# A change to a kernel

A Trainium2 kernel in Tile. Each change is traced through the code before it is run; then its result is given, and at the end why.

## The inputs

From the reference program:

~~~python
D_MODEL = 1024
BATCH = 1
SEQ = 1024
DEPTH = 1
GRID_W = 64
CTX_LEN = 256
H_A = 8
KV_A = 2
G_A = H_A // KV_A
DH_A = 64
WINDOW = 128
BLOCK = 128
BAND = BLOCK + 2 * WINDOW
H_B = 8
NOPE_B = 64
ROPE_B = 32
V_B = 64
Q_RANK = 384
KV_RANK = 256
MLA_SCALE = (NOPE_B + ROPE_B) ** -0.5
W_QA = H_A * DH_A
W_KA = KV_A * DH_A
W_VA = KV_A * DH_A
IN_WIDTHS = (W_QA, W_KA, W_VA, Q_RANK, KV_RANK, ROPE_B)
IN_DIM = sum(IN_WIDTHS)
SPLIT_POINTS = tuple(int(v) for v in np.cumsum(IN_WIDTHS)[:-1])
MIX_DIM = H_A * DH_A + H_B * V_B
N_EXPERTS = 16
CAP_FACTOR = 2
D_FF = 512
ROPE_BASE = 10000.0
EPS = 1e-6
kernel_name = "hybrid_swa_mla_ec_moe_dit"
_drawn_inputs = setup_inputs
def setup_inputs(seed: int = 0) -> dict:
    key = jax.random.key(seed)
    ks = jax.random.split(key, 20)
    f32 = jnp.float32
    L = DEPTH
    def nrm(k, shape, scale):
        return jax.random.normal(k, shape, f32) * scale
    return {
        "x": nrm(ks[0], (BATCH, SEQ, D_MODEL), 1.0),
        "c": nrm(ks[1], (BATCH, D_MODEL), 1.0),
        "ctx": nrm(ks[2], (BATCH, CTX_LEN, D_MODEL), 1.0),
        "c_ctx": nrm(ks[3], (D_MODEL,), 1.0),
        "w_mod": nrm(ks[4], (L, D_MODEL, 6 * D_MODEL), 0.5 * D_MODEL ** -0.5),
        "b_mod": nrm(ks[5], (L, 6 * D_MODEL), 0.01),
        "norm_attn": 1.0 + nrm(ks[6], (L, D_MODEL), 0.02),
        "norm_ffn": 1.0 + nrm(ks[7], (L, D_MODEL), 0.02),
        "w_in": nrm(ks[8], (L, D_MODEL, IN_DIM), D_MODEL ** -0.5),
        "sink": nrm(ks[9], (L, H_A), 0.5),
        "q_norm": 1.0 + nrm(ks[10], (L, Q_RANK), 0.02),
        "kv_norm": 1.0 + nrm(ks[11], (L, KV_RANK), 0.02),
        "w_q_up": nrm(ks[12], (L, Q_RANK, H_B * (NOPE_B + ROPE_B)), Q_RANK ** -0.5),
        "w_kv_up": nrm(ks[13], (L, KV_RANK, H_B * (NOPE_B + V_B)), KV_RANK ** -0.5),
        "w_out": nrm(ks[14], (L, MIX_DIM, D_MODEL), MIX_DIM ** -0.5),
        "w_router": nrm(ks[15], (L, D_MODEL, N_EXPERTS), D_MODEL ** -0.5),
        "w_gate": nrm(ks[16], (L, N_EXPERTS, D_MODEL, D_FF), D_MODEL ** -0.5),
        "w_up": nrm(ks[17], (L, N_EXPERTS, D_MODEL, D_FF), D_MODEL ** -0.5),
        "w_down": nrm(ks[18], (L, N_EXPERTS, D_FF, D_MODEL), D_FF ** -0.5),
        "norm_final": 1.0 + nrm(ks[19], (D_MODEL,), 0.02),
    }
def setup_inputs(seed=0):
    import zlib
    import numpy as np
    out = dict(_drawn_inputs(seed))
    spreads = {}
    factors = {'ctx': 3.433,
     'b_mod': 8.0,
     'norm_attn': 8.0,
     'norm_ffn': 8.0,
     'sink': 8.0,
     'q_norm': 8.0,
     'kv_norm': 8.0,
     'w_q_up': 3.516,
     'norm_final': 2.836}
    for name, (base, spread) in spreads.items():
        noise = np.random.default_rng([zlib.crc32(name.encode()), seed]).standard_normal(out[name].shape)
        drawn = base * np.exp(spread * noise) if base else spread * noise
        out[name] = __import__('jax').numpy.asarray(drawn.astype(out[name].dtype))
    for name, factor in factors.items():
        out[name] = (out[name] * factor).astype(out[name].dtype)
    return out
~~~

## The kernel

This version passes the check below. Parts that the changes do not touch are left out, as marked.

~~~python
from contextlib import ExitStack
import numpy as np
import concourse.bass as bass
import concourse.tile as tile
from concourse import mybir
from concourse._compat import with_exitstack
from concourse.masks import make_identity
F32 = mybir.dt.float32
F32R = mybir.dt.float32r
BF = mybir.dt.bfloat16
I32 = mybir.dt.int32
AF = mybir.ActivationFunctionType
OP = mybir.AluOpType
AX = mybir.AxisListType
PSUM = bass.MemoryType.PSUM
DRAM = bass.MemoryType.DRAM
D = 1024
S = 1024
CL = 256
NT = 8
NCT = 2
NK = NT + NCT
WIN = 1440
HA = 8
HB = 8
SC_A = 0.125
SC_B = 96 ** -0.5
NE = 16
# ... lines 29 to 32 left out
def f32(ap):
    return ap.bitcast(F32)
# ... lines 35 to 37 left out
def tile_backbone(ctx: ExitStack, tc, x, c, ctxt, c_ctx, w_mod, b_mod, norm_attn, norm_ffn, w_in,
# ... lines 39 to 47 left out
    class Pool:
        def __init__(self, name, side="left", space=None):
            kw = dict(name=name, bufs=1, side=side, reuse_waits="tile")
            if space is not None:
                kw["space"] = space
            self.g = tc.tile_pool(**kw)
            self.p = self.g.__enter__()
        def tile(self, shape, dt, name, bufs=1, tag=None):
            return self.p.tile(shape, dt, name=name, tag=tag or name, bufs=bufs)
        def close(self):
            self.g.__exit__(None, None, None)
# ... lines 59 to 62 left out
    def copy(eng, o, i, scale=None):
        if eng is act:
            if scale is None:
                act.activation(o, i, AF.Copy)
            else:
                act.activation(o, i, AF.Copy, scale=scale)
        else:
            eng.tensor_copy(o, i)
# ... lines 71 to 76 left out
    mixd = [dram.tile([D, 512], F32, f"mixd{i}") for i in range(2)]
    rcd = dram.tile([HA + HB, S], F32, "rcd")
    mrd = dram.tile([1, 2 * D], F32, "mrd")
    modd = dram.tile([4, D], F32, "modd")
    con = Pool("con")
    ident = con.tile([128, 128], F32, "ident")
    make_identity(nc, ident)
    identb = con.tile([128, 128], BF, "identb")
    dve.tensor_copy(identb, ident)
    vc = con.tile([128, 21], F32, "vc")
    cs = con.tile([128, 2, 8], F32, "cs")
    vr = con.tile([21, 128], F32, "vr")
    nc.sync.dma_start(out=vr[0:8], in_=c.rearrange("b (k p) -> (b k) p", p=128))
    nc.sync.dma_start(out=vr[8:16], in_=c_ctx.rearrange("(k p) -> k p", p=128))
    nc.sync.dma_start(out=vr[16:19], in_=q_norm.rearrange("l (k p) -> (l k) p", p=128))
# ... lines 92 to 98 stand in the diff
    pool.memset(neghalf, -0.5)
    def rstd_of(p, ss, n):
        r = p.tile([128, 1], F32, "rstd", bufs=4)
        pool.tensor_scalar(r, ss, 1.0 / n, EPS, op0=OP.mult, op1=OP.add)
        pool.tensor_tensor(out=r, in0=r, in1=neghalf, op=OP.pow)
# ... lines 104 to 109 left out
    p1a = Pool("p1a", side="right")
    p1c = Pool("p1c", side="right")
    cq = p1c.tile([128, NT, 384], F32, "cq")
    ra = p1c.tile([128, NT, 128], F32, "ra")
    qa = p1a.tile([128, NT, 512], F32, "qa")
    ka = p1a.tile([128, NK, 128], F32, "ka")
    va = p1a.tile([128, NK, 128], F32, "va")
    mq = p1a.tile([128, 3, 128], F32, "mq")
    mlr = p1b.tile([128, 2, 128], BF, "mlr")
    ph1 = Pool("ph1")
    shb = ph1.tile([128, D], F32, "shb")
    scb = ph1.tile([128, D], F32, "scb")
    ph1b = Pool("ph1b")
    wmp = Pool("wmp", side="right")
    psa = Pool("psa", space=PSUM)
    def bank(tag, shape=(128, 512)):
        return psa.tile(list(shape), F32, tag, bufs={"s": 3, "x": 2, "m": 3}[tag])
# ... lines 127 to 150 left out
        src = xr[t * 128:(t + 1) * 128] if t < NT else cr[(t - NT) * 128:(t - NT + 1) * 128]
# ... lines 152 to 159 left out
        act.activation(sjunk, xt, AF.Square, accum_out=ss)
# ... lines 161 to 192 left out
    def front(t, hs=None):
# ... lines 194 to 196 left out
        for sl in (slice(0, D),) if hs is None else [slice(512 * i, 512 * i + 512) for i in hs]:
# ... lines 198 to 203 left out
        hh, hl = hb[:, 0], hb[:, 1]
# ... lines 205 to 213 left out
        t1 = ph1b.tile([128, 512], F32, "rt1")[:, :nh * w]
# ... lines 215 to 226 left out
    ORDER = (0, 1, 2, 3, 4, 5, 6, 8, 9, 7)
# ... lines 228 to 248 left out
        pl = ph1b if lat and t != ORDER[-1] else p1b
        kt = t + NCT if lat else t - NT
        pk = ps[1] if lat else ps[0]
# ... lines 252 to 254 left out
        def first():
            act.activation(va[:, kt], pk[:, 128:256], AF.Copy)
            junk = ph1b.tile([128, 512], F32, "rt1") if lat else cjunk
            ss = pl.tile([128, 4], F32, "ss2", bufs=2)
            act.activation(junk[:, 0:256], pz[:, o:o + 256], AF.Square, accum_out=ss[:, 0:1])
            rs.append(rstd_of(pl, ss[:, 0:1], 256))
            if lat:
                act.activation(junk[:, 0:256], pk[:, 256:512], AF.Square, accum_out=ss[:, 1:2])
                act.activation(junk[:, 256:384], pz[:, 0:128], AF.Square, accum_out=ss[:, 2:3])
                pool.tensor_add(ss[:, 3:4], ss[:, 1:2], ss[:, 2:3])
                rs.append(rstd_of(pl, ss[:, 3:4], 384))
            else:
                act.activation(ka[:, kt], pk[:, 0:128], AF.Copy)
                act.activation(kr[:, kt], pz[:, 256:288], AF.Copy)
# ... lines 269 to 273 left out
        def ropes():
            if lat:
                rope(ka[:, kt].rearrange("p (h w) -> p h w", w=64),
                     pk[:, 0:128].rearrange("p (h w) -> p h w", w=64), ra[:, t], 64, 2, dve)
                rope(kr[:, kt].rearrange("p (h w) -> p h w", w=32),
                     pz[:, 384:416].rearrange("p (h w) -> p h w", w=32), rb[:, t], 32, 1, dve)
                rope(qa[:, t].rearrange("p (h w) -> p h w", w=64),
                     ps[0].rearrange("p (h w) -> p h w", w=64), ra[:, t], 64, 8, pool)
# ... lines 282 to 289 left out
    def win_split(k):
# ... lines 291 to 296 left out
        wil.append(l_)
    def late_consts():
        pool.memset(mq, 0.0)
        pool.affine_select(out=mq[:, 0], in_=mq[:, 0], pattern=[[1, 128]], compare_op=OP.is_ge, fill=NEG,
                           base=0, channel_multiplier=-1)
        pool.affine_select(out=mq[:, 2], in_=mq[:, 2], pattern=[[-1, 128]], compare_op=OP.is_ge, fill=NEG,
# ... lines 303 to 309 stand in the diff
    win_load(2)
    win_load(3)
    stats(0)
    mod_finish()
    wmp.close()
# ... lines 315 to 324 left out
    EV = {}
# ... lines 326 to 366 left out
    EV[1] = evac(1, ps01[1])
# ... lines 368 to 373 left out
    def swap():
        nc.sync.dma_start(out=scb, in_=mrd[0:1, D:].to_broadcast([128, D]))
        nc.sync.dma_start(out=shb, in_=mrd[0:1, 0:D].to_broadcast([128, D]))
    wqf = []
    def q_load():
        for k in range(3):
# ... lines 380 to 387 stand in the diff
    cq0 = []
    macc1 = ph1b.tile([128, 512], F32, "macc1")
    mbrow = qa[0:1, NT - 1, :]
# ... lines 391 to 416 left out
    def step(t, k):
# ... lines 418 to 425 left out
        if i + 1 == NK and k >= 5:
            cq0.append(cq_pe(0, k - 5))
    for t in ORDER[2:]:
        ps = proj((t,), lambda k, pss, t=t: step(t, k))[0]
        EV[t] = evac(t, ps)
    phw.close()
# ... lines 432 to 441 stand in the diff
        dve.scalar_tensor_tensor(cql[:, k, sl], pt, vc[:, 16 + k:17 + k], f32(cqh[:, k, sl]),
# ... lines 443 to 467 stand in the diff
            nc.sync.dma_start(out=r, in_=rcd[hh:hh + 1].to_broadcast([64, S]))
            st["r"] = r
        def s2():
            for hf in range(2):
                sl = slice(512 * hf, 512 * hf + 512)
                pool.tensor_mul(ou[0:64, sl], ou[0:64, sl], st["r"][:, sl])
# ... lines 474 to 491 stand in the diff
        def s1():
            pt = FB_[0]((64, 512))
            for j in range(4):
# ... lines 495 to 501 stand in the diff
            self.at = {}
            self.u = 0
        def add(self, u, f):
            self.at.setdefault(u, []).append(f)
        def run(self, units, emit_s, emit_pv, la):
            n = len(units)
            st = {}
            for u in range(n + la):
                self.u = u
                for f in self.at.pop(u, []):
                    f()
                if u < n:
                    st[u] = emit_s(u, units[u])
                if 1 <= u <= n:
                    st[u - 1][2]()
                if u >= la:
                    emit_pv(u - la, units[u - la], st.pop(u - la))
# ... lines 519 to 646 stand in the diff
                          start=(k == 0 and m == 0), stop=(k == 2 and m == 2))
        d3 = qb[:, t, g * 384:(g + 1) * 384].rearrange("p (h w) -> p h w", w=96)
        act.activation(d3, pq[:, :384].rearrange("p (h w) -> p h w", w=96), AF.Copy)
        r3 = d3[:, :, 64:96]
        t1 = ph2.tile([128, 4, 32], F32, "t1", bufs=2)
        t2 = ph2.tile([128, 4, 32], F32, "t2", bufs=2)
        pool.tensor_mul(t1, r3, rb[:, t, None, 0:32].to_broadcast([128, 4, 32]))
        v5 = lambda a: a.rearrange("p h (a c n) -> p h a c n", a=2, c=2)
        sn = rb[:, t, 32:64].rearrange("p (a c n) -> p a c n", a=2, c=2)
        for cc in range(2):
# ... lines 657 to 687 stand in the diff
            for j in range(2):
                pool.memset(macc[j], 0.0)
# ... lines 690 to 704 left out
        for k in range(8):
            R.add(u0 + du * k, lambda k=k: load(k))
            for j in range(2):
                R.add(u0 + du * k + (1 + j) * (du // 2) + du // 2, lambda j=j: accum(j))
        for j in range(2):
# ... lines 710 to 772 stand in the diff
        pt = bank("m")
        for t in range(t0, t1):
            pe.transpose(pt[:, (t - t0) * 128:(t - t0 + 1) * 128], ckv[:, t, k * 128:(k + 1) * 128], ident)
        act.activation(B2["cvh"][:, k, sl], pt[:, :n], AF.Copy, scale=vc[:, 19 + k:20 + k])
        dve.scalar_tensor_tensor(B2["cvl"][:, k, sl], pt[:, :n], vc[:, 19 + k:20 + k], f32(B2["cvh"][:, k, sl]),
                                 op0=OP.mult, op1=OP.subtract)
    def wkv_split(k, a):
# ... lines 780 to 840 stand in the diff
    for i in range(2):
        dve.tensor_copy(vh[i][:, :, 64], ones[:, 0:NK])
    QB = {}
    def prep_b(h):
        st = {}
        kh, kl, vv = khs[h % 2], kls[h % 2], vh[h % 2]
        steps = []
        def kprep():
            src = kn[:, h // 2]
# ... lines 850 to 857 left out
        def vprep():
            src = vb[:, :, h * 64:(h + 1) * 64]
            dve.tensor_copy(vv[:, :, 0:64], src)
            pool.tensor_sub(vv[:, :, 66:130], src, f32(vv[:, :, 0:64]))
        def alloc():
            st["q"] = pbq.tile([97, S], F32R, "qh", bufs=2)
            st["l"] = pbq.tile([96, S], F32R, "ql", bufs=2)
            QB[h] = (st["q"], st["l"], kh, kl, vv)
            st["m"] = pbq.tile([128, 8, 3], F32, "mx", bufs=2)
        def tr(b):
            pt = bank("m")
            for j in range(4):
                pe.transpose(pt[:96, j * 128:(j + 1) * 128], qb[:, 4 * b + j, h * 96:(h + 1) * 96], ident)
            sl = slice(b * 512, (b + 1) * 512)
            act.activation(st["q"][0:96, sl], pt[:96], AF.Copy)
            dve.tensor_sub(st["l"][:, sl], pt[:96], f32(st["q"][0:96, sl]))
# ... lines 874 to 878 left out
        def mxq(t):
            pm = bank("m").rearrange("p (a b) -> p a b", a=2)
# ... lines 881 to 884 left out
        def fin():
            nm = pbq.tile([128, 8], F32, "nm", bufs=2)
            dve.tensor_reduce(out=nm, in_=st["m"], axis=AX.X, op=OP.max, negate=True)
            st["nm"] = nm
        def fin2():
            nm = st["nm"]
            pt = bank("m")
            pe.transpose(pt[:8, :128], nm, ident)
            rr = pbq.tile([8, 128], F32R, "rr", bufs=2)
            act.activation(rr, pt[:8, :128], AF.Copy)
            pool.dma_start(out=st["q"][96:97, :], in_=rr)
        steps += [kprep, alloc, lambda: tr(0), lambda: tr(1)] + ([lambda: None] if h else [])
        for t in range(0, NT, 2):
            for tt in (t, t + 1):
                for j in range(2):
                    steps.append(lambda t=tt, j=j: mxp(t, j))
            steps.append(lambda t=t: mxq(t))
        steps.insert(13 if h else 12, vprep)
        steps += [lambda: None, fin] + ([lambda: None] * 3 if h else [None, None]) + [fin2]
        return steps
# ... lines 905 to 930 stand in the diff
    gab, shf, scf, gfb = (cst.tile([128, D], F32, n) for n in ("gab", "shf", "scf", "gfb"))
    pbt = Pool("pbt")
    PB[:] = [3, 5]
    for h in range(1, HB):
        steps = prep_b(h)
# ... lines 936 to 939 left out
    slots = [0, 1, 2, 3]
# ... lines 941 to 954 left out
    def early_load():
        qx = qbp.tile([128, NT, 768], F32R, "qb").rearrange("p a b -> p (a b)")
# ... lines 957 to 960 left out
        src = mixd[0].rearrange("(k p) t -> p k t", p=128)[:, 0:7, 0:256]
# ... lines 962 to 969 left out
    def s_b(u, un):
        h, hf, kc, first, last = un
        qh, ql, kh, kl, vv = QB[h]
        ps = bank("s")
        ks = slice(kc * 128, (kc + 1) * 128)
        qs = slice(hf * 512, (hf + 1) * 512)
# ... lines 976 to 982 stand in the diff
        ph, lo, _ = pp
        vv = QB[h][4]
        if first:
            xo[h, hf] = bank("x", (65, 512))
        xx = xo[h, hf]
        pe.matmul(xx, vv[:, kc, 0:65], ph, start=first, stop=False)
        pe.matmul(xx[0:64], vv[:, kc, 66:130], ph, start=False, stop=False)
        pe.matmul(xx, vv[:, kc, 0:65], lo, start=False, stop=last)
        if last:
            if hf == 0:
# ... lines 993 to 1002 stand in the diff
    pso = Pool("pso", space=PSUM)
    FB_[0] = lambda shape: pso.tile(list(shape), F32, "t", bufs=2)
    wow = [EQ["w"]]
    OS, MS = {}, {0: EQ["mx"]}
    def omm(t, k0, k1, ns=(0, 1)):
# ... lines 1008 to 1010 left out
        pp = OS[t]
        for k in range(k0, k1):
            for m, (a, b) in enumerate(((mh, 0), (mh, 1), (ml, 0))):
                for n in ns:
                    pe.matmul(pp[n], a[:, k], wow[k][b][:, n * 512:(n + 1) * 512],
                              start=(k == 0 and m == 0), stop=(k == 7 and m == 2))
    omm(0, 0, 1)
    for f in late_b:
# ... lines 1019 to 1024 stand in the diff
    mod = Pool("mod", side="right")
    affp = gfb[:, 0:256].rearrange("p (t e) -> p t e", e=32)
# ... lines 1027 to 1035 left out
    slot = mod.tile([128, CAP], F32, "slot")
    pool.iota(slot, pattern=[[1, CAP]], base=0, channel_multiplier=0, allow_small_or_imprecise_dtypes=True)
# ... lines 1038 to 1048 left out
    MX = {}
    def load_mix(g):
        m = po1.tile([128, 8, 256], F32, "mix") if g % 2 else EQ["m"]
        src = mixd[g // 2].rearrange("(k p) t -> p k t", p=128)[:, :, (g % 2) * 256:(g % 2) * 256 + 256]
# ... lines 1053 to 1070 left out
        sl = slice((t % 2) * 128, (t % 2) * 128 + 128)
# ... lines 1072 to 1075 left out
        m, _, src = MX[0]
        nc.sync.dma_start(out=m[:, 7:8], in_=src[:, 7:8])
    def msplit7():
        mh, ml, m, sl = MS[0]
# ... lines 1080 to 1100 left out
    def oev(t, ns=(0, 1)):
        last = t in (0, NT - 1)
        xt = MX[t // 2][1][t % 2]
        pp = OS[t]
# ... lines 1105 to 1118 left out
        last = t in (0, NT - 1)
# ... lines 1120 to 1131 left out
        pt = pso.tile([128, 512], F32, "t", bufs=2)
# ... lines 1133 to 1196 left out
        for _ in range(min(n, len(TK))):
            TK.pop(0)()
    PR = {}
# ... lines 1200 to 1206 left out
        pr = PR.pop(t)
        lg = po.tile([128, NE], F32, "lg", bufs=2)
        nm = po.tile([128, 2], F32, "nm", bufs=2)
        dve.tensor_reduce(out=nm[:, 0:1], in_=pr, axis=AX.X, op=OP.max, negate=True)
        act.activation(lg, pr, AF.Exp, bias=nm[:, 0:1], accum_out=nm[:, 1:2])
# ... lines 1212 to 1216 left out
        pt = pso.tile([128, 128], F32, "q", bufs=1)[:32 * n]
# ... lines 1218 to 1223 left out
    seq = []
# ... lines 1225 to 1234 left out
        st = stage()
# ... lines 1236 to 1251 left out
        hi, lo = W.pop(i)
# ... lines 1253 to 1330 left out
    pm = Pool("pm", side="right")
# ... lines 1332 to 1345 left out
    pp = psx.tile([128, NT, 2, NE], F32, "a", bufs=2)
    pe.matmul(pp, tri, ge, start=True, stop=False)
# ... lines 1348 to 1420 left out
        hh = GU.pop(e).rearrange("s (p k) -> s k p", k=4)
        pt = psx.tile([128, 512], F32, "t", bufs=2)
# ... lines 1423 to 1446 left out
        py = acc[e]
# ... lines 1448 to 1499 left out
    fin = {}
# ... lines 1501 to 1573 left out
        junk = cst.tile([128, D], F32, "gab")
        act.activation(junk, a, AF.Square, accum_out=ss)
# ... lines 1576 to 1603 left out
def kernel(**inputs):
# ... lines 1605 to 1608 left out
    def add(name, a):
        a = np.ascontiguousarray(a)
        arrays[f"in_{name}_dram"] = a
        args.append(nc.dram_tensor(f"in_{name}_dram", a.shape, mybir.dt.from_np(a.dtype),
                                   kind="ExternalInput").ap())
# ... lines 1614 to 1617 left out
    args.append(nc.dram_tensor("out_0_dram", (1, S, D), F32, kind="ExternalOutput").ap())
# ... lines 1619 to 1622 left out
~~~

## The check

Each version is built for the chip and then run in the instruction-level simulator with its race detector on. The run must end, and the outputs must be finite and agree with the reference within bounds. A version can fail by a data race, a semaphore race, a deadlock, NaN or inf, wrong values, a read of memory that it has not written, or a refusal by the build. The simulator fills memory that was never written with NaN and refuses most reads of bytes that still belong to an earlier tile. Tile gives a tile its slot at its first write; tiles of one tag take their slots in the order in which the code first writes them, while other ready work may be reordered; a deadlock over slots is found when the kernel is built. The race detector takes semaphore waits and drains, with what follows from them, as order. Queue order serves between TensorE's matmuls and transposes, except in the row-tile case below; on another engine it does not order a compute instruction's write after an earlier compute instruction's read, whatever the distance. It also counts as data races, when nothing orders them, two engines on one PSUM bank and 32-partition quadrant, reads included; two matmuls from different row tiles of one tiling mode into one bank and quadrant; and two Pool instructions in which different Q7 cores both read or both write the same 16 partitions, the cores being counted from each operand's start partition. A wait on an engine's compute instruction covers its earlier compute instructions. Most reads of SBUF or PSUM bytes last written under another tensor's name are refused, padding included.

## Change 1, to the kernel above

~~~diff
--- before.py
+++ after.py
@@ -92,7 +92,8 @@
     nc.sync.dma_start(out=vr[19:21], in_=kv_norm.rearrange("l (k p) -> (l k) p", p=128))
     sinkb = con.tile([128, HA], F32, "sinkb")
     nc.sync.dma_start(out=sinkb, in_=row(sink, 0, HA, 128))
-    sink8 = con.tile([128, HA], F32, "sink8")
+    nsink8 = con.tile([128, HA], F32, "nsink8")
+    sinkp = con.tile([128, 2], F32, "sinkp")
     ones = con.tile([128, 128], F32, "ones")
     dve.memset(ones, 1.0)
     neghalf = con.tile([128, 1], F32, "neghalf")
@@ -303,7 +304,10 @@
                            base=0, channel_multiplier=1)
         dve.tensor_copy(mlr[:, 0], mq[:, 2])
         dve.tensor_copy(mlr[:, 1], mq[:, 0])
-        dve.tensor_scalar(sink8, sinkb, 1.0 / SC_A, None, op0=OP.mult)
+        dve.tensor_scalar(nsink8, sinkb, -1.0 / SC_A, None, op0=OP.mult)
+        for h in range(HA):
+            pt_ = slice(32 * (h % 4), 32 * (h % 4) + 32)
+            pool.tensor_copy(sinkp[pt_, h // 4:h // 4 + 1], sinkb[pt_, h:h + 1])
     win_load(0)
     win_load(1)
     load_x(1)
@@ -380,8 +384,8 @@
             w = ph1b.tile([128, 768], F32, "wqf", bufs=BIG, tag="big")
             nc.sync.dma_start(out=w, in_=w_q_up.rearrange("l (k p) e -> p (l k) e", p=128)[:, k])
             wqf.append(w)
-    def cq_pe(b, k):
-        pt = bank("x" if b else "s")
+    def cq_pe(b, k, tag="s"):
+        pt = bank(tag)
         for j in range(4):
             pe.transpose(pt[:, j * 128:(j + 1) * 128], cq[:, 4 * b + j, k * 128:(k + 1) * 128], ident)
         return pt
@@ -432,10 +436,24 @@
     ph2 = Pool("ph2", side="right")
     wqh = ph2.tile([128, 3, 768], F32R, "wqh")
     wql = ph2.tile([128, 3, 768], F32R, "wql")
-    cqh = ph2.tile([128, 3, S], F32R, "cqh")
-    cql = ph2.tile([128, 3, S], F32R, "cql")
     for k in range(3):
         split(act, dve, wqh[:, k], wql[:, k], wqf[k])
+    first, last_scaled, ropes = EV[t]
+    first()
+    ropes()
+    ph1b.close()
+    ph1.close()
+    qbp = Pool("qbp")
+    qb = qbp.tile([128, NT, 768], F32, "qb")
+    pbk = Pool("pbk")
+    lx = pbk.tile([128, 4 * NK * 128], F32R, "kn")
+    hx = pbk.tile([128, NK * 512], F32R, "vb")
+    cql, cqh = (y[:, 0:3 * S].rearrange("p (k t) -> p k t", k=3) for y in (lx, hx))
+    pk = Pool("pk")
+    kst = [lx[:, 3 * S:3 * S + NK * 128], pk.tile([128, NK * 128], F32R, "ks1")]
+    k1t = [hx[0:65, 3 * S:3 * S + NK * 128], pk.tile([65, NK * 128], F32R, "k11")]
+    vah = pk.tile([128, NK, 2, 130], F32R, "vah")
+    vas = va.rearrange("p t (g d) -> p t g d", g=2)
     def cq_split(b, k, pt):
         sl = slice(512 * b, 512 * b + 512)
         act.activation(cqh[:, k, sl], pt, AF.Copy, scale=vc[:, 16 + k:17 + k])
@@ -443,25 +461,15 @@
                                  op0=OP.mult, op1=OP.subtract)
     for k in range(3):
         cq_split(0, k, cq0[k])
-    first, last_scaled, ropes = EV[t]
-    first()
-    ropes()
-    ph1b.close()
-    ph1.close()
-    qbp = Pool("qbp")
-    qb = qbp.tile([128, NT, 768], F32, "qb")
-    pk = Pool("pk")
-    def finish_steps(pl, h, ou, e8):
+    def finish_steps(pl, h, ou):
         st = {}
-        hh = h if e8 is not None else HA + h
+        hh = HA + h
         def s0():
             l8 = pl.tile([128, 8], F32, "l8", bufs=3)
             nc.scalar.dma_start(out=l8, in_=ou[64:65, :])
             st["l"] = l8
         def s1():
             l8 = st["l"]
-            if e8 is not None:
-                dve.tensor_add(l8, l8, e8)
             dve.reciprocal(l8, l8)
             nc.sync.dma_start(out=rcd[hh:hh + 1].rearrange("a (p j) -> (a p) j", j=8), in_=l8)
             r = pl.tile([64, S], F32, "rbc", bufs=1)
@@ -474,18 +482,16 @@
                 nc.sync.dma_start(out=mixd[hf][hh * 64:(hh + 1) * 64, :], in_=ou[0:64, sl])
         return list(zip((1, 6, 13), (s0, s1, s2)))
     FB_ = [lambda shape: bank("m", shape)]
-    def finish_fast(pl, h, ou, hf, e8):
+    def finish_fast(pl, ou, o, e4, put):
         st = {}
-        hh = h if e8 is not None else HA + h
-        o = 512 * hf
         def s0():
             pt = FB_[0]((128, 4))
             for j in range(4):
                 pe.matmul(pt[:, j:j + 1], ou[64:65, o + j * 128:o + (j + 1) * 128], ones[64:65, 0:1],
                           start=True, stop=True)
             st["l"] = pl.tile([128, 4], F32, "lf", bufs=2)
-            if e8 is not None:
-                dve.tensor_add(st["l"], pt, e8[:, 4 * hf:4 * hf + 4])
+            if e4 is not None:
+                dve.tensor_add(st["l"], pt, e4())
                 dve.reciprocal(st["l"], st["l"])
             else:
                 dve.reciprocal(st["l"], pt)
@@ -495,7 +501,7 @@
                 pe.matmul(pt[:, j * 128:(j + 1) * 128], st["l"][:, j:j + 1].to_broadcast([128, 64]), ident,
                           start=True, stop=True)
             dve.tensor_mul(ou[0:64, o:o + 512], ou[0:64, o:o + 512], pt)
-            nc.sync.dma_start(out=mixd[hf][hh * 64:(hh + 1) * 64, :], in_=ou[0:64, o:o + 512])
+            put()
         return list(zip((2, 3), (s0, s1)))
     class Runner:
         def __init__(self):
@@ -519,128 +525,29 @@
             late = [f for u in sorted(self.at) for f in self.at[u]]
             self.at = {}
             return late
-    DA = 0
-    PB = [3, 5]
-    def softmax_parts(pl, ps, n, scale):
-        pf = pl.tile([128, 512], F32, "pf", bufs=PB[0])
+    PB = [2, 4]
+    def softmax_parts(pl, ps, scale, keep=False):
+        pf = ps if keep else pl.tile([128, 512], F32, "pf", bufs=PB[0])
         ph = pl.tile([128, 512], F32R, "ph", bufs=PB[1])
         lo = pl.tile([128, 512], F32R, "pl", bufs=PB[1])
-        act.activation(ph[:, :n], ps[:, :n], AF.Exp, scale=scale)
-        act.activation(pf[:, :n], ps[:, :n], AF.Exp, scale=scale)
+        act.activation(ph, ps, AF.Exp, scale=scale)
+        act.activation(pf, ps, AF.Exp, scale=scale)
         return pf, ph, lo
-    kst = [pk.tile([128, NK * 128], F32R, f"ks{g}") for g in range(2)]
-    k1t = [pk.tile([65, NK * 128], F32R, f"k1{g}") for g in range(2)]
-    vah = pk.tile([128, NK, 2, 130], F32R, "vah")
-    vas = va.rearrange("p t (g d) -> p t g d", g=2)
     def va_prep(t0, t1):
         dve.tensor_copy(vah[:, t0:t1, :, 0:64], vas[:, t0:t1])
         pool.tensor_sub(vah[:, t0:t1, :, 66:130], vas[:, t0:t1], f32(vah[:, t0:t1, :, 0:64]))
-    KG = ((0, 2), (2, 6), (6, 10))
     def ka_prep(g, t0, t1):
         n = (t1 - t0) * 128
         pt = bank("m")
         for t in range(t0, t1):
-            pe.transpose(pt[:, (t - t0) * 128:(t - t0 + 1) * 128], ka[:, t], ident)
+            pe.transpose(pt[0:64, (t - t0) * 128:(t - t0 + 1) * 128], ka[:, t, 64 * g:64 * g + 64], ident)
         sl = slice(t0 * 128, t1 * 128)
-        pg, other = slice(64 * g, 64 * g + 64), slice(64 - 64 * g, 128 - 64 * g)
-        act.activation(kst[g][pg, sl], pt[pg, :n], AF.Copy)
-        if g:
-            dve.tensor_copy(kst[g][other, sl], f32(kst[g][pg, sl]))
-        dve.tensor_sub(kst[g][64:128, sl], pt[pg, :n], f32(kst[g][pg, sl]))
-    def k1_prep(g):
-        act.activation(k1t[g][0:64, :], f32(kst[g][0:64, :]), AF.Copy)
-        act.activation(k1t[g][64:65, :], ones[0:1, 0:1].to_broadcast([1, NK * 128]), AF.Copy)
-    QA, E8 = {}, {}
-    FK, FB = 2, 5
-    B2U = 0
-    def prep_a(pair):
-        g = pair // 2
-        hs = (2 * pair, 2 * pair + 1)
-        steps = []
-        q2, ql, mx, nm = {}, {}, {}, {}
-        def alloc():
-            for h in hs:
-                q2[h] = pk.tile([128, S], F32R, "q2", bufs=4)
-                ql[h] = pk.tile([65, S], F32R, "ql", bufs=4)
-                QA[h] = (q2[h], ql[h])
-                mx[h] = pk.tile([128, 8, 2], F32, "mx", bufs=4)
-            nm["v"] = pk.tile([128, 16], F32, "nm", bufs=2)
-        steps.append(alloc)
-        pts = {}
-        def tr(b):
-            pt = pts[b] = bank("m")
-            for j in range(4):
-                pe.transpose(pt[:, j * 128:(j + 1) * 128],
-                             qa[:, 4 * b + j, pair * 128:(pair + 1) * 128], ident)
-            act.activation(q2[hs[0]][0:64, b * 512:(b + 1) * 512], pt[0:64], AF.Copy)
-        def tr2(b):
-            act.activation(q2[hs[1]][64:128, b * 512:(b + 1) * 512], pts[b][64:128], AF.Copy)
-        def tr3(b):
-            pt = pts.pop(b)
-            sl = slice(b * 512, (b + 1) * 512)
-            for i, h in enumerate(hs):
-                u, v = slice(64 * i, 64 * i + 64), slice(64 - 64 * i, 128 - 64 * i)
-                dve.tensor_sub(ql[h][0:64, sl], pt[u], f32(q2[h][u, sl]))
-                copy(dve if pair else act, q2[h][v, sl], f32(q2[h][u, sl]))
-        steps += [lambda: tr(0), lambda: tr2(0), lambda: tr3(0), lambda: tr(1), lambda: tr2(1), lambda: tr3(1), lambda: None]
-        def mxc(h, t):
-            pm = bank("m").rearrange("p (a b) -> p a b", a=2)
-            for j in range(2):
-                pe.matmul(pm[:, j], q2[h][0:64, (t + j) * 128:(t + j + 1) * 128], kst[g][0:64, 0:256],
-                          start=True, stop=True)
-            dve.tensor_reduce(out=mx[h][:, t:t + 2, 0], in_=pm, axis=AX.X, op=OP.max)
-        def mxb(h, t):
-            j0, j1 = max(t - 1, 0), min(t + 2, NT)
-            n = (j1 - j0) * 128
-            pm = bank("m")
-            pe.matmul(pm[:, :n], q2[h][0:64, t * 128:(t + 1) * 128],
-                      kst[g][0:64, (NCT + j0) * 128:(NCT + j1) * 128], start=True, stop=True)
-            junk = pk.tile([128, 384], F32, "mjunk")
-            mo = j0 - (t - 1)
-            dve.tensor_tensor_reduce(out=junk[:, :n], in0=pm[:, :n],
-                                     in1=mq[:, mo:mo + (j1 - j0)].rearrange("p a b -> p (a b)"),
-                                     scale=1.0, scalar=-3e38, op0=OP.add, op1=OP.max,
-                                     accum_out=mx[h][:, t, 1:2])
-        for h in hs:
-            for t in range(0, NT, 2):
-                steps.append(lambda h=h, t=t: (mxc(h, t), mxb(h, t)))
-                steps.append(lambda h=h, t=t: mxb(h, t + 1))
-        def fin():
-            for i, h in enumerate(hs):
-                v = nm["v"][:, 8 * i:8 * i + 8]
-                dve.tensor_max(v, mx[h][:, :, 0], mx[h][:, :, 1])
-                dve.tensor_scalar(v, v, sink8[:, h:h + 1], -1.0, op0=OP.max, op1=OP.mult)
-        def fin2():
-            pt = bank("m")
-            pe.transpose(pt[:16, :128], nm["v"], ident)
-            rr = pk.tile([16, 128], F32R, "rr", bufs=2)
-            act.activation(rr, pt[:16, :128], AF.Copy)
-            for i, h in enumerate(hs):
-                pool.dma_start(out=ql[h][64:65, :], in_=rr[8 * i:8 * i + 8, :])
-                E8[h] = pk.tile([128, 8], F32, "e8", bufs=6)
-                if h < HA - 1:
-                    nc.sync.dma_start(out=E8[h], in_=f32(rr[8 * i:8 * i + 8, :]))
-        def fin3():
-            for h in hs:
-                src = E8[h] if h < HA - 1 else nm["v"][:, 8:16]
-                act.activation(E8[h], src, AF.Exp, scale=SC_A, bias=sinkb[:, h:h + 1])
-        steps += [fin, lambda: None, fin2, lambda: None, lambda: None, fin3]
-        return steps
-    units = []
-    for h in range(HA):
-        for hf in range(2):
-            lst = [(0, 512 * hf, 512 * hf + 512, None)]
-            for j in range(NT):
-                b0, b1 = max(j - 1, 4 * hf), min(j + 1, 4 * hf + 3)
-                if b0 <= b1:
-                    lst.append((NCT + j, b0 * 128, (b1 + 1) * 128, j))
-            lst.append((1, 512 * hf, 512 * hf + 512, None))
-            for i, (kc, q0, q1, j) in enumerate(lst):
-                units.append((h, hf, kc, q0, q1, j, i == 0, i == len(lst) - 1))
-    R = Runner()
-    per_pair = len(units) // 4
-    def q_up(t, g):
-        pq = bank("s")
+        act.activation(kst[g][0:64, sl], pt[0:64, :n], AF.Copy)
+        dve.tensor_sub(kst[g][64:128, sl], pt[0:64, :n], f32(kst[g][0:64, sl]))
+        act.activation(k1t[g][0:64, sl], f32(kst[g][0:64, sl]), AF.Copy)
+        act.activation(k1t[g][64:65, sl], ones[0:1, 0:1].to_broadcast([1, n]), AF.Copy)
+    def q_up(t, g, tag="m"):
+        pq = bank(tag)
         for k in range(3):
             for m, (st, mv) in enumerate(((cqh, wqh), (cqh, wql), (cql, wqh))):
                 pe.matmul(pq[:, :384], st[:, k, t * 128:(t + 1) * 128], mv[:, k, g * 384:(g + 1) * 384],
@@ -657,31 +564,135 @@
             pool.tensor_mul(v5(t2)[:, :, :, cc], v5(r3)[:, :, :, 1 - cc],
                             sn[:, None, :, cc].to_broadcast([128, 4, 2, 8]))
         pool.tensor_add(r3, t1, t2)
-    sa = prep_a(0)
-    Q = [lambda t=t, g=g: q_up(t, g) for t in range(NT) for g in range(2)]
-    KA = [lambda t0=t0, t1=t1: ka_prep(0, t0, t1) for t0, t1 in KG]
-    for f in (sa[0], Q[0], KA[0], KA[1], Q[1], last_scaled, sa[1], Q[2], sa[2], sa[3], KA[2], Q[3], sa[4], Q[4], sa[5], sa[6]):
-        f()
-    sa = sa[7:]
-    fill = Q[5:]
-    for i in range(3):
-        fill.insert(2 * i, lambda k=i: cq_split(1, k, cq_pe(1, k)))
-    fill.insert(8, lambda: dve.tensor_copy(vah[:, :, :, 64], ones[:, 0:2 * NK].rearrange("p (a b) -> p a b", b=2)))
-    for i, t in enumerate((0, 5)):
-        fill.insert(7 + 2 * i, lambda t=t: va_prep(t, t + 5))
-    fill.insert(10, lambda: k1_prep(0))
-    late_ = [lambda t0=t0, t1=t1: ka_prep(1, t0, t1) for t0, t1 in KG] + [lambda: k1_prep(1)]
-    for i, f in enumerate(late_):
-        fill.insert(len(fill) - 3 + i, f)
-    seq = []
-    nf, ns = len(fill) - FK, len(sa)
-    for i in range(max(nf, ns)):
-        seq += fill[i * nf // ns:(i + 1) * nf // ns] if i < ns else []
-        seq += sa[i:i + 1]
-    for f in seq + fill[nf:]:
-        f()
-    ph2.close()
-    p1c.close()
+    pa = Pool("pa")
+    BL = [(g, b) for g in range(2) for b in range(NT)]
+    QA, E4, NM, U0 = {}, {}, {}, {}
+    units = []
+    for i, (g, b) in enumerate(BL):
+        U0[i] = len(units)
+        ch = [(0, None)] + [(NCT + j, {1: 0, 0: None, -1: 1}[b - j]) for j in range(max(b - 1, 0), min(b + 2, NT))]
+        ch.append((1, None))
+        for n, (kc, m) in enumerate(ch):
+            units.append((i, kc, m, n == 0, n == len(ch) - 1))
+    HALF = U0[NT]
+    R = Runner()
+    def prep_blk(i):
+        g, b = BL[i]
+        st = {}
+        def tr():
+            st["q"] = q2 = pa.tile([128, 512], F32R, "q2", bufs=3)
+            st["l"] = pa.tile([65, 512], F32R, "ql", bufs=3)
+            st["x"] = pa.tile([128, 4, 2], F32, "mx", bufs=3)
+            QA[i] = (q2, st["l"])
+            pt = st["p"] = bank("m")
+            for j in range(4):
+                h = 4 * g + j
+                pe.transpose(pt[0:64, j * 128:(j + 1) * 128], qa[:, b, h * 64:(h + 1) * 64], ident)
+            act.activation(q2[0:64], pt[0:64], AF.Copy)
+        def low():
+            dve.tensor_copy(st["q"][64:128], f32(st["q"][0:64]))
+            dve.tensor_sub(st["l"][0:64], st.pop("p")[0:64], f32(st["q"][0:64]))
+        def mxc(a):
+            pm = bank("m").rearrange("p (a b) -> p a b", a=2)
+            for j in range(2):
+                pe.matmul(pm[:, j], st["q"][:, (2 * a + j) * 128:(2 * a + j + 1) * 128], kst[g][:, 0:256],
+                          start=True, stop=True)
+            dve.tensor_reduce(out=st["x"][:, 2 * a:2 * a + 2, 0], in_=pm, axis=AX.X, op=OP.max)
+        def mxb(j):
+            j0, j1 = max(b - 1, 0), min(b + 2, NT)
+            n = (j1 - j0) * 128
+            pm = bank("m")
+            pe.matmul(pm[:, :n], st["q"][:, j * 128:(j + 1) * 128],
+                      kst[g][:, (NCT + j0) * 128:(NCT + j1) * 128], start=True, stop=True)
+            junk = pa.tile([128, 384], F32, "mjunk")
+            mo = j0 - (b - 1)
+            dve.tensor_tensor_reduce(out=junk[:, :n], in0=pm[:, :n],
+                                     in1=mq[:, mo:mo + (j1 - j0)].rearrange("p a b -> p (a b)"),
+                                     scale=1.0, scalar=-3e38, op0=OP.add, op1=OP.max,
+                                     accum_out=st["x"][:, j, 1:2])
+        def fin():
+            v = pa.tile([128, 4], F32, "mv", bufs=2)
+            st["n"] = nm = pa.tile([128, 4], F32R, "nm", bufs=3)
+            dve.tensor_max(v, st["x"][:, :, 0], st["x"][:, :, 1])
+            dve.scalar_tensor_tensor(nm, v, -1.0, nsink8[:, 4 * g:4 * g + 4], op0=OP.mult, op1=OP.min)
+        def fin2():
+            pt = bank("m")
+            pe.transpose(pt[:4, :128], f32(st["n"]), ident)
+            rr = pa.tile([4, 128], F32R, "rr", bufs=2)
+            act.activation(rr, pt[:4, :128], AF.Copy)
+            nc.sync.dma_start(out=f32(st["l"][64:65, :]), in_=f32(rr))
+            if i == len(BL) - 1:
+                NM[i] = st["n"]
+            else:
+                E4[i] = pa.tile([128, 4], F32, "e4", bufs=4)
+                nc.sync.dma_start(out=E4[i], in_=f32(rr))
+        def fin3():
+            if i < len(BL) - 1:
+                act.activation(E4[i], E4[i], AF.Exp, scale=SC_A, bias=sinkp[:, g:g + 1])
+        return [tr, low, lambda: (mxc(0), mxb(0)), lambda: mxb(1), lambda: (mxc(1), mxb(2)), lambda: mxb(3),
+                fin, fin2, fin3]
+    def blk_out(i, ou):
+        g, b = BL[i]
+        c0 = (b % 4) * 128
+        nc.sync.dma_start(out=mixd[b // 4][256 * g:256 * g + 256, c0:c0 + 128].rearrange("(j d) t -> d j t", j=4),
+                          in_=ou[0:64].rearrange("d (j t) -> d j t", j=4))
+    def blk_finish(i, ou):
+        st = {}
+        dr_ = rcd[i // 2:i // 2 + 1, (i % 2) * 512:(i % 2) * 512 + 512]
+        def s0():
+            st["l"] = pa.tile([128, 4], F32, "l4", bufs=3)
+            nc.scalar.dma_start(out=st["l"], in_=ou[64:65, :])
+        def s1():
+            dve.tensor_add(st["l"], st["l"], E4.pop(i))
+            dve.reciprocal(st["l"], st["l"])
+            nc.sync.dma_start(out=dr_.rearrange("a (p j) -> (a p) j", j=4), in_=st["l"])
+            st["r"] = pa.tile([64, 512], F32, "rbc", bufs=1)
+            nc.sync.dma_start(out=st["r"], in_=dr_.to_broadcast([64, 512]))
+        def s2():
+            pool.tensor_mul(ou[0:64], ou[0:64], st["r"])
+            blk_out(i, ou)
+        return list(zip((1, 3, 6), (s0, s1, s2)))
+    xo = {}
+    OU = {}
+    def s_a(u, un):
+        i, kc, m, first, last = un
+        g = BL[i][0]
+        q2, ql = QA[i]
+        ps = bank("s")
+        ks = slice(kc * 128, (kc + 1) * 128)
+        pe.matmul(ps, kst[g][:, ks], q2, start=True, stop=False)
+        pe.matmul(ps, k1t[g][:, ks], ql, start=False, stop=m is None)
+        if m is not None:
+            pe.matmul(ps.rearrange("p (a b) -> p a b", a=4), identb, mlr[:, m, None, :].to_broadcast([128, 4, 128]),
+                      start=False, stop=True)
+        on_dve = u % 2 == 1 or u >= len(units) - 3
+        pf, ph, lo = softmax_parts(pa, ps, SC_A, on_dve)
+        return ph, lo, lambda: (dve if on_dve else pool).tensor_sub(lo, pf, f32(ph))
+    def pv_a(u, un, pp):
+        i, kc, m, first, last = un
+        g = BL[i][0]
+        ph, lo, _ = pp
+        if first:
+            xo["a"] = bank("x", (65, 512))
+        xx = xo["a"]
+        pe.matmul(xx, vah[:, kc, g, 0:65], ph, start=first, stop=False)
+        pe.matmul(xx[0:64], vah[:, kc, g, 66:130], ph, start=False, stop=False)
+        pe.matmul(xx, vah[:, kc, g, 0:65], lo, start=False, stop=last)
+        if last:
+            ou = pa.tile([65, 512], F32, "ou", bufs=3)
+            act.activation(ou, xx, AF.Copy)
+            if i == len(BL) - 1:
+                def e4():
+                    e = pa.tile([128, 4], F32, "e4", bufs=4)
+                    dve.scalar_tensor_tensor(e, f32(NM[i]), SC_A, sinkb[:, 4 * g:4 * g + 4], op0=OP.mult, op1=OP.add)
+                    act.activation(e, e, AF.Exp)
+                    return e
+                e = e4()
+                steps = finish_fast(pa, ou, 0, lambda: e, lambda: blk_out(i, ou))
+            else:
+                steps = blk_finish(i, ou)
+            for d, f in steps:
+                R.add(R.u + d, f)
     def mod_rest(jj, macc, wtile, u0, du):
         pend = []
         def init():
@@ -710,63 +721,18 @@
             for n in range(2):
                 R.add(u0 + 9 * du + 2 + 2 * (2 * j + n), lambda j=j, n=n: red(j, n))
             R.add(u0 + 9 * du + 10 + 2 * j, lambda j=j: nc.sync.dma_start(out=modd[jj + j:jj + j + 1, :], in_=macc[j][0:1]))
-    pa = Pool("pa")
-    for pr in range(1, 4):
-        steps = prep_a(pr)
-        base = (pr - 1) * per_pair
-        for i, f in enumerate(steps):
-            R.add(max(base - 2, 1) + i * (per_pair - 2) // len(steps), f)
-    xo = {}
-    OU = {}
-    def s_a(u, un):
-        h, hf, kc, q0, q1, j, first, last = un
-        g = h // 4
-        q2, ql = QA[h]
-        n = q1 - q0
-        ps = bank("s")
-        ks = slice(kc * 128, (kc + 1) * 128)
-        masks = []
-        if j is not None:
-            for m, b in ((0, j + 1), (1, j - 1)):
-                if q0 <= b * 128 < q1:
-                    masks.append((m, b * 128 - q0))
-        pe.matmul(ps[:, :n], kst[g][:, ks], q2[:, q0:q1], start=True, stop=False)
-        pe.matmul(ps[:, :n], k1t[g][:, ks], ql[:, q0:q1], start=False, stop=not masks)
-        for i, (m, o) in enumerate(masks):
-            pe.matmul(ps[:, o:o + 128], identb, mlr[:, m], start=False, stop=i == len(masks) - 1)
-        pf, ph, lo = softmax_parts(pa, ps, n, SC_A)
-        return ph, lo, lambda: (dve if u % 2 or u >= 3 * per_pair + DA else pool).tensor_sub(lo[:, :n], pf[:, :n], f32(ph[:, :n]))
-    def pv_a(u, un, pp):
-        h, hf, kc, q0, q1, j, first, last = un
-        g = h // 4
-        ph, lo, _ = pp
-        n = q1 - q0
-        if first:
-            xo[h, hf] = bank("x", (65, 512))
-        xx = xo[h, hf]
-        o = q0 - 512 * hf
-        pe.matmul(xx[:, o:o + n], vah[:, kc, g, 0:65], ph[:, :n], start=first, stop=False)
-        pe.matmul(xx[0:64, o:o + n], vah[:, kc, g, 66:130], ph[:, :n], start=False, stop=False)
-        pe.matmul(xx[:, o:o + n], vah[:, kc, g, 0:65], lo[:, :n], start=False, stop=last)
-        if last:
-            if hf == 0:
-                OU[h] = pa.tile([65, S], F32, "ou", bufs=2)
-            act.activation(OU[h][:, 512 * hf:512 * hf + 512], xx, AF.Copy)
-            if h == HA - 1:
-                for d, f in finish_fast(pa, h, OU[h], hf, E8[h]):
-                    R.add(R.u + d, f)
-            elif hf == 1:
-                for d, f in (finish_steps(pa, h, OU[h], E8[h])):
-                    R.add(R.u + d, f)
     TG = ((0, 4), (4, 8), (8, 10))
     B2 = {}
     def open_b2():
-        p1a.close()
-        B2["p"] = ph2 = Pool("ph2b", side="right")
-        B2["w"] = pa.tile([128, 2, D], F32, "wm2")
+        ph2.close()
+        p1c.close()
+        B2["p"] = p = Pool("ph2b", side="right")
+        B2["kn"] = pbk.tile([128, 4, NK * 128], F32, "kn")
+        B2["vb"] = pbk.tile([128, NK, 512], F32, "vb")
+        B2["w"] = B2["vb"][:, 6:10].rearrange("p (k a) e -> p k (a e)", k=2)
         nc.sync.dma_start(out=B2["w"], in_=w_kv_up.rearrange("l (k p) e -> p (l k) e", p=128))
         for n, w in (("cvh", NK * 128), ("cvl", NK * 128), ("wkh", 512), ("wkl", 512), ("wvh", 512), ("wvl", 512)):
-            B2[n] = ph2.tile([128, 2, w], F32R, n)
+            B2[n] = p.tile([128, 2, w], F32R, n)
     def ckv_trans(t0, t1, k):
         n = (t1 - t0) * 128
         sl = slice(t0 * 128, t1 * 128)
@@ -780,61 +746,75 @@
         w4 = B2["w"][:, k].rearrange("p (h a d) -> p h a d", a=2, d=64)
         v3 = lambda x: x[:, k].rearrange("p (h d) -> p h d", d=64)
         split(act, dve, v3(B2["wvh" if a else "wkh"]), v3(B2["wvl" if a else "wkl"]), w4[:, :, a])
-    R.add(3 * per_pair + B2U, open_b2)
-    fill = [lambda k=k, g=g: ckv_trans(*g, k) for g in TG for k in range(2)]
-    fill += [lambda k=k, a=a: wkv_split(k, a) for a in range(2) for k in range(2)]
-    for i, f in enumerate(fill):
-        R.add(3 * per_pair + B2U + 2 + i * (per_pair - B2U - 4) // len(fill), f)
     def kr_pe(t0, t1):
         pt = bank("s")
         for t in range(t0, t1):
             pe.transpose(pt[:32, (t - t0) * 128:(t - t0 + 1) * 128], kr[:, t], ident)
         return pt
-    late = R.run(units, s_a, pv_a, 4)
-    cvh, cvl, wkh, wkl, wvh, wvl = (B2[n] for n in ("cvh", "cvl", "wkh", "wkl", "wvh", "wvl"))
-    def kn_pe(pr, t0, t1, tag):
+    def kn_mm(pr, t0, t1):
         n = (t1 - t0) * 128
         sl = slice(t0 * 128, t1 * 128)
-        pt = bank(tag)
+        pt = bank("m")
         for k in range(2):
-            for m, (st, mv) in enumerate(((wkh, cvh), (wkl, cvh), (wkh, cvl))):
-                pe.matmul(pt[:, :n], st[:, k, pr * 128:(pr + 1) * 128], mv[:, k, sl],
+            for m, (st, mv) in enumerate((("wkh", "cvh"), ("wkl", "cvh"), ("wkh", "cvl"))):
+                pe.matmul(pt[:, :n], B2[st][:, k, pr * 128:(pr + 1) * 128], B2[mv][:, k, sl],
                           start=(k == 0 and m == 0), stop=(k == 1 and m == 2))
-        return pt
+        act.activation(B2["kn"][:, pr, sl], pt[:, :n], AF.Copy)
+    def v_mm(t):
+        pt = bank("m")
+        for k in range(2):
+            for m, (st, mv) in enumerate((("cvh", "wvh"), ("cvh", "wvl"), ("cvl", "wvh"))):
+                pe.matmul(pt, B2[st][:, k, t * 128:(t + 1) * 128], B2[mv][:, k], start=(k == 0 and m == 0),
+                          stop=(k == 1 and m == 2))
+        act.copy(B2["vb"][:, t], pt)
+    Q = [lambda t=t, g=g: q_up(t, g) for t in range(NT) for g in range(2)]
+    CQ1 = [lambda k=k: cq_split(1, k, cq_pe(1, k, "m")) for k in range(3)]
+    p0, p1 = prep_blk(0), prep_blk(1)
+    NQP = 6
+    pre = [Q[0], lambda: ka_prep(0, 0, 4), p0[0], Q[1], lambda: va_prep(0, 5), p0[1], p0[2], p0[3], Q[2], p0[4], p0[5],
+           p1[0], Q[3], p0[6], lambda: ka_prep(0, 4, 8), p1[1], p0[7], Q[4],
+           lambda: dve.tensor_copy(vah[:, :, :, 64], ones[:, 0:2 * NK].rearrange("p (a b) -> p a b", b=2)),
+           p1[2], p1[3], last_scaled, p1[4], Q[5], p0[8]]
+    for f in pre:
+        f()
+    for d, f in zip((0, 1, 1, 4), p1[5:]):
+        R.add(d, f)
+    OFFS = {10: (0, 1, 2, 3, 4, 5, 6, 7, 10), 9: (0, 1, 2, 3, 4, 5, 5, 6, 9), 8: (0, 1, 2, 2, 3, 4, 4, 5, 8)}
+    for i in range(2, len(BL)):
+        for d, f in zip(OFFS[U0[i] - U0[i - 2]], prep_blk(i)):
+            R.add(U0[i - 2] + d, f)
+    fill1 = [lambda: va_prep(5, 10), lambda: ka_prep(0, 8, 10), *CQ1, *Q[6:], *(lambda t0=t0: ka_prep(1, t0, min(t0 + 4, NK)) for t0 in (0, 4, 8))]
+    for i, f in enumerate(fill1):
+        R.add(1 + i * (HALF - 8) // len(fill1), f)
+    KV = [lambda k=k, g=g: ckv_trans(*g, k) for g in TG for k in range(2)]
+    for n, f in enumerate((lambda k=k, a=a: wkv_split(k, a)) for a in range(2) for k in range(2)):
+        KV.insert(2 + 2 * n if n < 2 else 5 + n, f)
+    KV += [lambda pr=pr, g=g: kn_mm(pr, *g) for pr in range(1) for g in TG]
+    KV += [lambda t=t: v_mm(t) for t in range(NK)]
+    KV += [lambda pr=pr, g=g: kn_mm(pr, *g) for pr in range(1, 4) for g in TG]
+    NKV = 22
+    R.add(HALF, open_b2)
+    for i in range(NKV):
+        R.add(HALF + 3 + i * (len(units) - HALF - 5) // NKV, KV[i])
+    KV = KV[NKV:]
+    late = R.run(units, s_a, pv_a, 3)
     krt = [kr_pe(*g) for g in TG]
-    late[0]()
-    kn0 = [kn_pe(0, *TG[0], "x")]
-    for f in late[1:]:
+    for f in late:
         f()
-    kn0.append(kn_pe(0, *TG[1], "m"))
+        KV.pop(0)()
     pa.close()
     pk.close()
-    pbk = Pool("pbk")
-    kn = pbk.tile([128, 4, NK * 128], F32, "kn")
-    vb = pbk.tile([128, NK, 512], F32, "vb")
-    khs = [pbk.tile([97, NK * 128], F32R, f"kh{i}") for i in range(2)]
-    kls = [pbk.tile([96, NK * 128], F32R, f"kl{i}") for i in range(2)]
+    kn, vb = B2["kn"], B2["vb"]
+    pbk2 = Pool("pbk2")
+    khs = [pbk2.tile([97, NK * 128], F32R, f"kh{i}") for i in range(2)]
+    kls = [pbk2.tile([96, NK * 128], F32R, f"kl{i}") for i in range(2)]
     pbq = Pool("pbq")
     def kr_copy():
         act.copy(khs[1][64:96, :], f32(khs[0][64:96, :]))
         act.copy(kls[1][64:96, :], f32(kls[0][64:96, :]))
-    def kn_ev(pr, t0, t1, pt):
-        act.activation(kn[:, pr, t0 * 128:t1 * 128], pt[:, :(t1 - t0) * 128], AF.Copy)
-    def kn_mm(pr, t0, t1):
-        kn_ev(pr, t0, t1, kn_pe(pr, t0, t1, "s"))
-    def v_mm(t):
-        pt = bank("x")
-        for k in range(2):
-            for m, (st, mv) in enumerate(((cvh, wvh), (cvh, wvl), (cvl, wvh))):
-                pe.matmul(pt, st[:, k, t * 128:(t + 1) * 128], mv[:, k], start=(k == 0 and m == 0),
-                          stop=(k == 1 and m == 2))
-        (act.copy if t % 2 else dve.tensor_copy)(vb[:, t], pt)
     for (t0, t1), pt in zip(TG, krt):
         sl = slice(t0 * 128, t1 * 128)
         split(act, dve, khs[0][64:96, sl], kls[0][64:96, sl], pt[:32, :(t1 - t0) * 128])
-    for g, pt in zip(TG, kn0):
-        kn_ev(0, *g, pt)
-    kn_mm(0, *TG[2])
     for q in range(2):
         dve.tensor_copy(khs[q][96:97, :], ones[0:1, 0:1].to_broadcast([1, NK * 128]))
     vh = [pbq.tile([128, NK, 130], F32R, f"vh{i}") for i in range(2)]
@@ -905,26 +885,22 @@
     units = [(h, hf, kc, kc == 0, kc == NK - 1) for h in range(HB) for hf in range(2) for kc in range(NK)]
     per = 2 * NK
     sb = prep_b(0)
-    fill = [lambda t=t: v_mm(t) for t in range(NK)]
-    fill += [lambda pr=pr, g=g: kn_mm(pr, *g) for pr in range(1, 4) for g in TG]
-    fill.insert(8, kr_copy)
     vp = sb.pop(12)
+    kr_copy()
     for f in sb[:4]:
         f()
-        fill.pop(0)()
+        if KV:
+            KV.pop(0)()
     sb = sb[4:]
-    while sb or fill:
-        if fill and (len(fill) > FB or not sb):
-            fill.pop(0)()
-        if sb:
-            f = sb.pop(0)
-            if f is None:
-                if fill:
-                    fill.pop(0)()
-            else:
-                f()
+    nkv, nsb = len(KV), len(sb)
+    for i, f in enumerate(sb):
+        while len(KV) > nkv - (i + 1) * nkv // nsb:
+            KV.pop(0)()
+        if f is not None:
+            f()
     vp()
     B2["p"].close()
+    p1a.close()
     p1b.close()
     wms = Pool("wms", side="right")
     cst = Pool("cst", side="right")
@@ -976,7 +952,7 @@
         pe.matmul(ps, kh[:, ks], qh[:, qs], start=True, stop=False)
         pe.matmul(ps, kh[0:96, ks], ql[:, qs], start=False, stop=False)
         pe.matmul(ps, kl[:, ks], qh[0:96, qs], start=False, stop=True)
-        pf, ph, lo = softmax_parts(pbt, ps, 512, SC_B)
+        pf, ph, lo = softmax_parts(pbt, ps, SC_B)
         return ph, lo, lambda: (pool if u % 2 and u < len(units) - 8 else dve).tensor_sub(lo, pf, f32(ph))
     def pv_b(u, un, pp):
         h, hf, kc, first, last = un
@@ -993,10 +969,12 @@
                 OU[h] = pbt.tile([65, S], F32, "ou", bufs=2)
             act.activation(OU[h][:, 512 * hf:512 * hf + 512], xx, AF.Copy)
             if h == HB - 1:
-                for d, f in finish_fast(pbt, h, OU[h], hf, None):
+                hh, o, ou = HA + h, 512 * hf, OU[h]
+                put = lambda: nc.sync.dma_start(out=mixd[hf][hh * 64:(hh + 1) * 64, :], in_=ou[0:64, o:o + 512])
+                for d, f in finish_fast(pbt, ou, o, None, put):
                     R.add(R.u + d, f)
             elif hf == 1:
-                for d, f in (finish_steps(pbt, h, OU[h], None)):
+                for d, f in finish_steps(pbt, h, OU[h]):
                     R.add(R.u + d, f)
     late_b = R.run(units, s_b, pv_b, 4)
     psa.close()
@@ -1019,6 +997,7 @@
         f()
     pbt.close()
     pbq.close()
+    pbk2.close()
     pbk.close()
     wms2 = Pool("wms2", side="right")
     slots[:0] = [4, 5]
~~~

### Trace

1. Hunks, in order.
- `sink8` becomes `nsink8` (negated), and `sinkp` [128,2] is added in `con`.
- `late_consts` gains eight Pool copies into 32-partition slices of `sinkp`.
- `cq_pe` takes a tag.
- `ph2` loses `cqh/cql`. `pbk` opens early with `lx` (tag "kn") and `hx` (tag "vb"), whose views hold `cql/cqh`, `kst[0]` and `k1t[0]`.
- `finish_steps` and `finish_fast` are re-parametrised.
- `softmax_parts` can keep `pf` in PSUM.
- `ka_prep` transposes 64 columns.
- Attention A runs per (kv head, block): `prep_blk`, `blk_finish`, `s_a`, `pv_a`.
- `open_b2` moves to `HALF` and retakes tags "kn" and "vb". `KV` work is spread over the runner. `pbk2` is added, and `p1a` closes later.

2. `sinkp` layout. `rr` is [4,128], sent by DMA into `E4` [128,4]. Flat index h·128+t goes to partition index//4, so partitions 32h..32h+31 hold head h. The copies put head h at `32 * (h % 4)`, column `h // 4`, which equals g. The layout matches `bias=sinkp[:, g:g+1]`, and the eight copies fill all 128 partitions of both columns.

3. Are those Pool copies ordered with their neighbours? h=1 is `pool.tensor_copy(sinkp[32:64, 0:1], sinkb[32:64, 1:2])`. Cores are counted from the operand's start, so cores 0 and 1 read and write partitions 32-63. Just before on Pool, `affine_select` on `mq[:, 2]` covers 128 partitions from 0, so cores 2 and 3 read and write 32-63. The copy needs only the `sinkb` DMA. It touches neither `mq` nor anything derived from it, and the DVE copies into `mlr` wait on Pool, not the reverse. The Trainium skill's GPSIMD page says consecutive Pool instructions are no barrier between Q7 cores. For h=2 and 3 (starts 64 and 96) cores 0 and 1 meet cores 4-7 in the same way. No data dependence orders the pair, and the check counts this as a data race. A wait that the builder adds for partition overlap alone is not visible in the code.

4. Other Pool compute in the printed hunks starts at 0: `ou[0:64]`, `lo`, `t1`, `vah`. There core k serves 16k in every instruction, so in the printed hunks only the `sinkp` copies shift cores.

5. Views. `lx` holds 5120 words: `cql` at 0..3071, `kst[0]` at 3072..4351. `hx` is alike. Does retaking the tags wait on something later? Blocks have 4,5,5,5,5,5,5,4 units, so `HALF`=38. The last `kst[0]` read is unit 37, and the last `fill1` entry (18 of them) runs at 1+17·30//18=29. `open_b2` at 38 runs before unit 38 is emitted. All readers precede the new tiles.

6. Does `B2["w"]` inside `vb[:, 6:10]` get overwritten early? `KV` places the four `wkv_split` at positions 2, 4, 7, 8, and `v_mm(6)` comes at 19. The write after read is inside one tile, which Tile tracks. `KV` has 32 entries, 22 of them in the runner.

7. Slots. `q2` has three: block i is written at U0[i-2], and block i-3's last score is at U0[i-2]-1. `e4` has four: block i is written at about U0[i-2]+7, while E4[i-3] is consumed by U0[i-2]+5. "m" has three: in `pre`, `tr` holds one until `low`, with one transient beside it. Which tag the last projection uses is left out; if `pz` holds an "m", three still suffice.

8. Readiness. `ka_prep(1, ...)` runs at 26, 27 and 29; block 8's `mxc` is at U0[6]+2=31. `ka_prep(0,8,10)` at u=2 precedes block 5. `va_prep(5,10)` at u=1 precedes tile 5 in block 2 (u≥9). U0[i]-U0[i-2] is 8, 9 or 10, all keys of `OFFS`.

9. Values. `nm` is min(-v, -sink/SC_A), the old negated maximum. Mask {1:0, -1:1}[b-j] matches old (0, j+1), (1, j-1). `blk_out` writes row 256g+64j+d, which is head 4g+j. `rcd` rows i//2 are 0..7, and phase B uses 8 upward. For block 15, `NM` is [token, head], as the four one-column matmuls of `finish_fast` give.

10. PSUM kept as `pf`: ACT rewrites `ps` after its own read, and DVE then subtracts. One tile, so Tile orders it. DVE has one PSUM input and the Pool branch keeps SBUF `pf`. The bank frees before "s" is needed a third time.

11. The DMA into `f32(st["l"][64:65, :])` has F32 on both sides, so HWDGE makes no cast. Whether the builder wants an F32R producer for a matmul operand is not stated.

12. Space at the attention peak, in bytes. Left: `con` about 2080, `qb` 24576, `pbk` 40960, `pk` 20640, `pa` about 44096, giving 132352. Right: `p1a` 28160, `p1c` 16384, `ph2` 20480, 65024 in all; `p1b` is partly hidden, about 15300. Total about 212676 against about 212,800. The hidden lines decide, so it stays open. `ph2b` is 36864, exactly `p1c` plus `ph2`.

13. Tail. Late holds three entries: block 14's `s2` and two of `finish_fast`. Ten `KV` entries remain, enough for three pops. `kn` pair 0 is done before `kprep`; `vp()` follows the emptied `KV`. Pools close in stack order.

14. Weighing. The Pool copies at starts 32, 64 and 96 beside full-width Pool work have no visible ordering, on every schedule. The tight space and the F32 DMA into an F32R row remain possible build refusals. Slots, deadlock and values close. The forecast is a data race on Pool, with doubt over a builder wait.

Verdict before the run: it fails with a data race (chance of passing: 42 in 100).

### Result

The version passed the check. It also gave the right result on a Trainium2 chip.

## Why change 1 passed

A near version deadlocked:

~~~text
DeadlockException: Deadlock detected!
Tile q2_2866 (needed by I-2874, InstActivation from kernel.py::591) is waiting for a slot of tag 'q2' (without tag= or offset=, a tile's tag is its name) of pool 'pa' (bufs=3); all of that tag's slots are held by q2_2392, q2_2562, q2_2731.
Tile m_2904 (needed by I-2905, InstMatmult from kernel.py::543) is waiting for a slot of tag 'm' (without tag= or offset=, a tile's tag is its name) of pool 'psa' (bufs=3); all of that tag's slots are held by m_2869, m_2875, m_2898.
If the tiles on a line above must be live at the same time, raise bufs= for their tag or give some of them another tag.
  line 1598, in kernel: with tile.TileContext(nc) as tc:
~~~

From that version to this one:

~~~diff
--- before.py
+++ after.py
@@ -630,6 +630,6 @@
             if i < len(BL) - 1:
                 act.activation(E4[i], E4[i], AF.Exp, scale=SC_A, bias=sinkp[:, g:g + 1])
-        return [tr, low, lambda: mxc(0), lambda: mxb(0), lambda: mxb(1), lambda: mxc(1), lambda: mxb(2),
-                lambda: mxb(3), fin, fin2, lambda: None, fin3]
+        return [tr, low, lambda: (mxc(0), mxb(0)), lambda: mxb(1), lambda: (mxc(1), mxb(2)), lambda: mxb(3),
+                fin, fin2, fin3]
     def blk_out(i, ou):
         g, b = BL[i]
@@ -773,15 +773,15 @@
     NQP = 6
     pre = [Q[0], lambda: ka_prep(0, 0, 4), p0[0], Q[1], lambda: va_prep(0, 5), p0[1], p0[2], p0[3], Q[2], p0[4], p0[5],
-           p0[6], Q[3], p0[7], p0[8], p1[0], lambda: ka_prep(0, 4, 8), p1[1], p0[9], Q[4],
+           p1[0], Q[3], p0[6], lambda: ka_prep(0, 4, 8), p1[1], p0[7], Q[4],
            lambda: dve.tensor_copy(vah[:, :, :, 64], ones[:, 0:2 * NK].rearrange("p (a b) -> p a b", b=2)),
-           p1[2], p1[3], last_scaled, p1[4], Q[5], p1[5], p0[11], p1[6]]
+           p1[2], p1[3], last_scaled, p1[4], Q[5], p0[8]]
     for f in pre:
         f()
-    for j, f in enumerate(p1[7:]):
-        R.add(j, f)
+    for d, f in zip((0, 1, 1, 4), p1[5:]):
+        R.add(d, f)
+    OFFS = {10: (0, 1, 2, 3, 4, 5, 6, 7, 10), 9: (0, 1, 2, 3, 4, 5, 5, 6, 9), 8: (0, 1, 2, 2, 3, 4, 4, 5, 8)}
     for i in range(2, len(BL)):
-        steps = prep_blk(i)
-        for j, f in enumerate(steps):
-            R.add(max(U0[i] - len(steps) + j, 1), f)
+        for d, f in zip(OFFS[U0[i] - U0[i - 2]], prep_blk(i)):
+            R.add(U0[i - 2] + d, f)
     fill1 = [lambda: va_prep(5, 10), lambda: ka_prep(0, 8, 10), *CQ1, *Q[6:], *(lambda t0=t0: ka_prep(1, t0, min(t0 + 4, NK)) for t0 in (0, 4, 8))]
     for i, f in enumerate(fill1):
~~~

The easiest break was tag `q2` in `pa`, which has `bufs=3`. `OFFS` starts with 0 and `R.add(U0[i - 2] + d, f)` runs `tr` of block i at `U0[i-2]`. Block i-3's last score is emitted one unit earlier, so its slot needs nothing emitted later.

The near version placed twelve steps from `U0[i] - len(steps)`. For block 8 that is 38-12=26, while block 5 still had units up to 28. Counting ids forward fits this block; this is likely, as the message names no block. `m_2869` would be `tr`'s bank, held because I-2874 waits for `q2`. `m_2875` would be a `ka_prep(1, ...)` bank whose ACT evacuation follows I-2874. `m_2898` would be the bank of block 7's `mxc(1)`, which the near version emits first at unit 27. The next `ka_prep` transpose, I-2905, then finds no `m`, and block 5's last scores lie behind it on TensorE. Earlier blocks were written early too (block 3 at unit 2, block 0 ending at 3).

The rule is in the message and the check: same-tag tiles get slots in code order at their first write, and wait while all of the tag's slots are held; here a `q2` slot frees only after its readers.

The trace in hindsight. Step 3 went wrong, and step 14 ranked it first. Step 3 said "No data dependence orders the pair, and the check counts this as a data race", though it admitted that a builder's wait was not visible. Step 14 then wrote "on every schedule". The core counting was right (start 32 puts cores 0 and 1 on partitions 32-63) and the hazard is real. Missing data dependence was taken as missing order, unverified. The run reported no race, so something ordered the pairs there; the printed lines do not show what.

Step 12's space total and step 11's F32 write into `ql`, left as doubts, were no build fault in the passing version.

Step 7 held the deciding fact: block i's `q2` is written at `U0[i-2]`, block i-3's last score is at `U0[i-2]-1`. Its `m` count covered chiefly `pre`, not the runner's `ka_prep` beside `tr`, `mxc` and `mxb`.

To carry over. When preparation is interleaved with a software pipeline, compare each rotating tile's first write with the last emitted read of the tile `bufs` places earlier, and check whether a stuck writer also holds the PSUM slots which that read's queue needs. Missing data dependence in Tile code shows a question about order between Pool instructions, not yet a race.
